# A change to a kernel

A Trainium2 kernel in raw Bass. Each change is traced through the code before it is run; then its result is given, and at the end why.

## The inputs

From the reference program:

~~~python
D_MODEL = 1024
BATCH = 1
SEQ = 512
DEPTH = 1
HEAD_DIM = 64
N_HEADS = D_MODEL // HEAD_DIM
NSA_HEADS = N_HEADS // 2
SWA_HEADS = N_HEADS - NSA_HEADS
NSA_KV = 2
NSA_GROUP = NSA_HEADS // NSA_KV
SWA_KV = 2
SWA_GROUP = SWA_HEADS // SWA_KV
MIX_WIDTH = (NSA_HEADS + SWA_HEADS) * HEAD_DIM
SWA_WINDOW = 128
NSA_WINDOW = 512
CMP_LEN = 32
CMP_STRIDE = 16
CMP_HIDDEN = 256
SLC_BLOCK = 64
SLC_TOPK = 16
NSA_BRANCHES = 3
BAND_QBLOCK = 128
SLC_QCHUNK = 64
D_FF = 2816
CONV_WIDTH = 3
ROPE_THETA = 10000.0
RMS_EPS = 1e-6
NEG = -1e30
BIG = 1e9
IN_SIZES = [
    NSA_HEADS * HEAD_DIM,
    NSA_KV * HEAD_DIM, NSA_KV * HEAD_DIM,
    NSA_KV * HEAD_DIM, NSA_KV * HEAD_DIM,
    NSA_KV * HEAD_DIM, NSA_KV * HEAD_DIM,
    NSA_HEADS * NSA_BRANCHES,
    SWA_HEADS * HEAD_DIM,
    SWA_KV * HEAD_DIM, SWA_KV * HEAD_DIM,
]
IN_WIDTH = int(sum(IN_SIZES))
IN_SPLITS = [int(v) for v in np.cumsum(IN_SIZES)[:-1]]
DEPTH_2 = 2
BLOCK_Q = 128
EPS = 1e-6
NEG_INF = -1e30
def setup_inputs(seed=0):
    out = dict(first_inputs(seed))
    for name, value in second_inputs(seed + 1).items():
        if name != "x":
            out[name + "_2"] = value
    return out
def setup_inputs(seed=0):
    import zlib
    import numpy as np
    out = dict(_drawn_inputs(seed))
    spreads = {}
    factors = {'swa_sinks': 6.745,
     'conv_b': 2.997,
     'l0_mla_q_a_norm_2': 8.0,
     'l0_mla_kv_a_norm_2': 2.849,
     'l0_mla_q_norm_2': 8.0,
     'l0_mla_k_norm_2': 8.0,
     'l1_fox_q_norm_2': 4.805,
     'l1_fox_k_norm_2': 5.897}
    for name, (base, spread) in spreads.items():
        noise = np.random.default_rng([zlib.crc32(name.encode()), seed]).standard_normal(out[name].shape)
        drawn = base * np.exp(spread * noise) if base else spread * noise
        out[name] = __import__('jax').numpy.asarray(drawn.astype(out[name].dtype))
    for name, factor in factors.items():
        out[name] = (out[name] * factor).astype(out[name].dtype)
    return out
~~~

## The kernel

This version passes the check below. Parts that the changes do not touch are left out, as marked.

~~~python
from contextlib import ExitStack
import concourse.bass as bass
from concourse import mybir
P = 128
SEQ = 512
D = 1024
NT = SEQ // P
KD = D // P
DFF = 2816
KF = DFF // P
HD = 64
EPS = 1e-6
# ... lines 13 to 16 left out
QR, KVR, ROPE = 256, 128, 32
MQK = 96
CMP, CMPS = 32, 16
# ... lines 20 to 33 left out
class Order:
    def __init__(self, sem):
        self.sem, self.n, self.base, self.before, self.newest = sem, 0, 0, 0, None
# ... lines 37 to 40 left out
    def done(self, sem, value):
        self.newest = (sem, value)
        return sem, 1
    def latest(self):
        return self.newest
    def enter(self, j, per):
        self.before, self.n = self.n, 0
        self.base = self.before + j * per
    def leave(self, count, per):
        assert self.n == per, f"{self.n} steps in the loop's body"
        self.n, self.base = self.before + count * per, 0
def build(nc, A, out):
# ... lines 53 to 67 left out
    for what in ("tp", "hi", "lo"):
        share("norm", what, [(p, 2 * NT) for p in NORMS])
    share("norm", "sq", [(p, NT if p in WHOLE else 2 * NT) for p in RMS])
    share("norm", "var", [(p, NT) for p in RMS])
    share("norm", "y", [(p, NT) for p in RMS])
    share("norm", "xn", [(p, NT) for p in RMS])
# ... lines 74 to 85 left out
    def at(name, value):
        name, start = shared.get(name, (name, 0))
        return sem(name), value + start
# ... lines 89 to 91 left out
    def bank(b, n=W, at=0, rows=P):
        return ps[0:rows, b * W + at:b * W + at + n]
# ... lines 94 to 104 left out
    band = sb("band", [P, P], BF16)
# ... lines 106 to 130 left out
    xt_hi = sb("xt_hi", [P, KD, SEQ], F32R, lay)
    xt_lo = sb("xt_lo", [P, KD, SEQ], F32R, lay)
# ... lines 133 to 136 left out
    prob_t = sb("prob_t", [P, 2, SEQ], F32, lay)
# ... lines 138 to 145 left out
    x_hold = sb("x_hold", [P, 2 * KD, SEQ], F32, lay)
# ... lines 147 to 197 left out
    turn = sb("turn", [P, NT, ROPE // 2], F32, u)
# ... lines 199 to 215 left out
    phases = {}
    for name, n in (("in1", 5), ("cmp", 2), ("out1", 2), ("up1", 11), ("down1", 6), ("in2", 4), ("mla", 1),
                    ("out2", 2), ("up2", 11), ("down2", 6), ("in3", 7), ("out3", 2), ("up3", 11), ("down3", 6)):
        phases[name] = Phase(name, g, n)
# ... lines 220 to 223 left out
    def sp_slab(e, n, parts):
        if not isinstance(n, int) or n >= 2:
            e.wait_ge(split, 2 * n - 2)
        for off, src in parts:
            k, c = src.shape[1], src.shape[2]
# ... lines 229 to 233 left out
            e.dma_start(dst, src).then_inc(raw_full[n_slot(n)], 32 // len(parts))
# ... lines 235 to 238 left out
    def sp_group(e, grp, slabs, stride=W):
        STRIDE[0] = stride
        for s, parts in enumerate(slabs):
            SLOT[0] = s
            sp_slab(e, 4 * grp + s, parts)
# ... lines 244 to 278 left out
    def _(e):
        ph = phases
# ... lines 281 to 365 left out
    def _(e):
# ... lines 367 to 369 left out
        for m in (causal, strict, band):
# ... lines 371 to 381 left out
        sel(band[:, :], ALU.is_ge, NEG, -1, [[1, P]], -1)
# ... lines 383 to 386 left out
        ph = phases
# ... lines 388 to 450 left out
    def emptied(e, name, plan, i):
        _, _, k, count = plan[i]
        e.wait_ge(*at(f"{name}_tp{k}", count))
# ... lines 454 to 457 left out
    def pe_turn(e, name, plan, c, tok_waits):
# ... lines 459 to 461 left out
        for i, (cc, (off, w, _, _), _, _) in enumerate(plan):
# ... lines 463 to 468 left out
            m.then_inc(sem(f"{name}_tp"), 1)
    def pe_project(e, name, chunks, plan, tok_waits, xt, turn, lag):
        g0 = phases[name].g0
        def tile(c, s, t, n):
            for k in range(2):
                hi, lo = x_model(2 * s + k, t)
                m = mm3(e, bank(EVEN[t], n), hi, lo, w_hi[:, s, k * W:k * W + n], w_lo[:, s, k * W:k * W + n],
                        s == 0 and k == 0, s == 3 and k == 1)
            if s == 3 and t < 3:
                m.then_inc(sem(f"{name}_acc"), 1)
            return m
        def slab_there(c, s):
            e.wait_ge(split, 2 * (4 * (g0 + c) + s + 1))
# ... lines 482 to 488 stand in the diff
                for t in range(3):
                    if s == 0:
                        if t >= NT - lag:
                            turn(t)
                        input_there(t)
                    tile(0, s, t, chunks[0])
                if s == 1:
                    turn(3)
            input_there(3)
            for s in range(4):
                tile(0, s, 3, chunks[0]).then_inc(slab_used, 1)
        for c in range(1, len(chunks)):
            for s in range(4):
                slab_there(c, s)
                for t in range(NT):
                    if s == 0:
                        e.wait_ge(*at(f"{name}_copy", 4 * c - 3 + t))
                    m = tile(c, s, t, chunks[c])
# ... lines 507 to 509 left out
        pe_turn(e, name, plan, len(chunks) - 1, tok_waits(len(chunks) - 1))
    def x_model(k, t):
# ... lines 512 to 529 left out
            return (ODD, EVEN)[c][t]
        return 4 * c + t
    def pe_to_xt(e, name, src, ready, t):
        e.wait_ge(*ready(t))
        for q in range(2):
            i = 2 * t + q
            if i >= 4 and name in ("n1", "x2", "x3"):
                e.wait_ge(*at(f"{name}_lo", i - 3))
            for k in range(4):
# ... lines 539 to 555 stand in the diff
        for i, k in enumerate(kt):
            hi, lo = x_of(k, t)
            m = mm3(e, bank(out_bank(name, c, t)), hi, lo, w_hi[:, s % 4, i * W:(i + 1) * W],
                    w_lo[:, s % 4, i * W:(i + 1) * W], k == 0, k == last)
        if k == last and t < 3:
            m.then_inc(sem(f"{name}_acc"), 1)
        return m
    def pe_slabs(e, name, c, s0, kts, x_of, hid=None):
        phase = phases[name]
        per = phase.groups // 2
        last = DOWN_KTS[-1][-1] if hid else KD - 1
        for s, kt in enumerate(kts, s0):
# ... lines 568 to 570 left out
            for t in range(NT):
                m = slab_tile(e, name, c, s, kt, x_of, last, t)
            m.then_inc(slab_used, 1)
    def pe_tiles(e, name, c, s0, kts, x_of, last, after):
        phase = phases[name]
        per = phase.groups // 2
        for t in range(NT):
            for s, kt in enumerate(kts, s0):
                if t == 0:
                    e.wait_ge(split, 2 * (4 * (per * c + phase.g0) + s) + 2)
                m = slab_tile(e, name, c, s, kt, x_of, last, t)
                if t == 3:
                    m.then_inc(slab_used, 1)
            if after:
                after(t)
# ... lines 586 to 595 stand in the diff
        for c in range(2):
            pe_slabs(e, name, c, 0, DOWN_KTS[:8] if c else DOWN_KTS, x_hidden, up)
        pe_tiles(e, name, 1, 8, DOWN_KTS[8:], x_hidden, KF - 1, pe_after(turn_next, lag))
    OUT_KTS = [(2 * s, 2 * s + 1) for s in range(4)]
    DOWN_KTS = [(2 * s, 2 * s + 1) for s in range(10)] + [(20,), (21,)]
    def pe_up(e, name, xt, turn, lag):
        g0 = phases[name].g0
        def tile(odd, s, j, T):
            for k in range(2):
                kt = 2 * s + k
                m = mm3(e, bank((ODD if odd else EVEN)[j], T.stop - T.start, T.start),
                        w_hi[:, s, k * W + j * P:k * W + (j + 1) * P], w_lo[:, s, k * W + j * P:k * W + (j + 1) * P],
                        xt_hi[:, kt, T], xt_lo[:, kt, T], kt == 0, kt == KD - 1)
            return m
# ... lines 610 to 619 left out
        for T, tiles in ((slice(0, SEQ // 2), 2), (slice(SEQ // 2, SEQ), 4)):
            e.wait_ge(*at(f"{xt}_lo", 2 * tiles))
            for s in range(4):
# ... lines 623 to 629 left out
                    m.then_inc(slab_used, 1)
                elif s == 3:
                    for t in range(NT - lag, NT):
                        turn(t)
        with e.Fori(0, 5) as j:
            chunk(2 * j + 1, 1)
            chunk(2 * j + 2, 0)
    def columns(ap3, hd):
        return lambda kt: (ap3[:, kt, hd * HD:(hd + 1) * HD] if isinstance(hd, int)
# ... lines 639 to 644 stand in the diff
            hh, i = k // 4, 3 - k % 4
            k0, k1 = span(cfg, i)
            n = (k1 - k0) * P
            if k % 4 == 0:
                e.wait_ge(*at(f"{name}_q", 2 * j + (hh + 1)))
            o = bank(k % 4, n)
            e.matmul(o, q_st[0:cfg["dh"], hh, i * P:(i + 1) * P], cfg["k"](2 * j + hh)[:, k0 * P:k1 * P],
                     start=True, stop=False)
            last = k1 - k0 - 1
            if cfg["band"] and i > 0:
                e.matmul(bank(k % 4, P), ident_b[:, :], band[:, :], start=False, stop=False)
            e.matmul(bank(k % 4, P, last * P), ident_b[:, :], cfg["mask"][:, :], start=False, stop=True).then_inc(
                sem(f"{name}_qk"), 1)
        def turn_probs(j, k):
            k0, k1 = span(cfg, 3 - k % 4)
            e.wait_ge(*at(f"{name}_p", 8 * j + (k + 1)))
            for x in range(k1 - k0):
                m = e.transpose(bank(4 + k % 2, P, x * P), prob[:, k % 4, x * P:(x + 1) * P], ident[:, :])
            m.then_inc(sem(f"{name}_tp"), 1)
        def values(j, k):
            k0, k1 = span(cfg, 3 - k % 4)
            v = cfg["v"](2 * j + k // 4)
            e.wait_ge(*at(f"{name}_pt", 8 * j + (k + 1)))
            e.wait_ge(*at(f"{name}_ofree", 8 * j + (k + 1)))
            for x in range(k1 - k0):
                m = e.matmul(bank(6 + k % 2, HD), prob_t[:, k % 2, x * P:(x + 1) * P], v(k0 + x),
                             start=x == 0, stop=x == k1 - k0 - 1)
            m.then_inc(sem(f"{name}_pv"), 1)
        for s, v in cfg["start"]:
# ... lines 674 to 691 stand in the diff
    att = {
        "nsa": dict(name="nsa", iters=8, look=2, dh=HD, band=False, mask=causal,
                    k=lambda hd: heads(kt1, hd // 4 + 2), v=lambda hd: columns(v1, hd // 4),
                    start=[at("cat_fin", NT), at("in1_tpa", 13), at("in1_tpd", 13), at("in1_copy", 20)]),
        "swa": dict(name="swa", iters=4, look=2, dh=HD, band=True, mask=causal,
                    k=lambda hd: heads(kt1, hd // 4 + 6), v=lambda hd: columns(v1, hd // 4 + 4),
                    start=[at("nsa_ofree", 66)]),
        "att2": dict(name="att2", iters=4, look=2, dh=MQK, band=False, mask=causal,
                     k=lambda hd: heads(km, hd), v=lambda hd: columns(v2, hd),
                     start=[at("mla_tpa", 8), at("mla_tpd", 8), at("mla_copy", 16)]),
        "stk": dict(name="stk", iters=4, look=3, dh=HD, band=False, mask=strict,
                    k=lambda hd: heads(ksb, hd), v=lambda hd: columns(v2, hd + 8),
                    start=[at("att2_ofree", 34)]),
        "fox": dict(name="fox", iters=8, look=2, dh=HD + 2, band=False, mask=causal,
# ... lines 706 to 709 left out
    def _(e):
# ... lines 711 to 722 left out
        def turn(name):
            return lambda t: pe_to_xt(e, name, xn_of, xn_ready(name), t)
        tokd = {0: 4, 1: 8, 2: 12, 3: 16, 4: 20}
        pe_project(e, "in1", [n for _, n in IN1], t_plan(T_IN1),
                   lambda c: [at("in1_copy", 4 * c + 4), at("in1_tok", tokd[c])], "n0", turn("n0"), NT)
# ... lines 728 to 730 left out
        g0 = phases["cmp"].g0
# ... lines 732 to 774 left out
        pe_out(e, "out1", "n1_lo", turn("n1"), turn("n3"), 2)
        pe_up(e, "up1", "n3", turn("n3"), 2)
        pe_down(e, "down1", "up1", turn("n5"), 2)
        pe_project(e, "in2", [n for _, n in IN2], t_plan(T_IN2),
                   lambda c: [at("in2_copy", 4 * c + 4)] + [at("in2_tok", 4)] * (c == 0), "n5", turn("n5"), 2)
# ... lines 780 to 782 left out
        gm = phases["mla"].g0
        for c in range(4):
            e.wait_ge(split, 2 * (4 * gm + c + 1))
            n = 384 if c < 2 else W
            for t in range(NT):
                if c > 0:
                    e.wait_ge(*at("mla_copy", 4 * c - 3 + t))
                elif t == 0:
# ... lines 791 to 807 left out
        pe_out(e, "out2", "x2_lo", lambda t: pe_to_xt(e, "x2", lambda t: v2[:, t, :], lambda t: at("stk_ofree", 34), t),
               turn("n6"), 1)
        pe_up(e, "up2", "n6", turn("n6"), 1)
        pe_down(e, "down2", "up2", turn("n7"), 1)
        g3 = phases["in3"].g0
# ... lines 813 to 828 left out
        pe_project(e, "in3", [16] + [W] * 6, plan, tok3_waits, "n7", turn("n7"), 1)
        pe_attend(e, att["fox"])
        pe_out(e, "out3", "x3_lo", lambda t: pe_to_xt(e, "x3", lambda t: v3[:, t, :], lambda t: at("fox_ofree", 66), t),
               turn("n8"), 1)
        pe_up(e, "up3", "n8", turn("n8"), 1)
        pe_down(e, "down3", "up3", None, 0)
    def small_loads(e):
        full = sem("small_full")
        ld = lambda dst, src: e.dma_start(dst, src).then_inc(full, 16)
# ... lines 838 to 844 left out
        for dst, src in ((inv_f, A["inv_freq"]), (sink, A["swa_sinks"][0]), (g_qa, A["l0_mla_q_a_norm_2"]),
# ... lines 846 to 848 left out
            ld(dst[:, :], src.partition_broadcast(P))
        ld(w2_sb[:, :, :, :].rearrange("p k x d -> p (k x) d"),
           A["cmp_w2"][0].rearrange("k (x p) d -> p (k x) d", p=P))
    def act_rstd(e, od, name, k, n, a=0):
        e.wait_ge(*at(f"{name}_var", k))
        e.activation(sq_a[:, a:a + n], var[:, a:a + n], ACT.Ln).then_inc(*od.own())
        e.wait_ge(*od.latest())
        e.activation(rstd[:, a:a + n], sq_a[:, a:a + n], ACT.Exp, scale=-0.5).then_inc(*od.done(*at(f"{name}_y", k)))
    def act_square(e, od, src, n, column, sq, value):
        if od.newest:
            e.wait_ge(*od.latest())
        e.activation(dump[:, 0:n], src, ACT.Square, accum_out=ss[:, column:column + 1]).then_inc(
            *od.done(*at(sq, value)))
    def act_high(e, od, name, t):
        for i in (2 * t, 2 * t + 1):
            q = i % 2
            e.wait_ge(*at(f"{name}_tp", i + 1))
            e.activation(xt_hi[:, 4 * q:4 * q + 4, t * P:(t + 1) * P],
                         bank(turn_bank(name, i)).rearrange("p (k s) -> p k s", k=4), ACT.Copy).then_inc(
                *od.done(*at(f"{name}_hi", i + 1)))
    def act_norm(e, od, name, src, parts, ready, lag):
        for t in range(NT):
            for x in range(parts):
# ... lines 872 to 880 stand in the diff
        return bank(out_bank(name, c, t))
    def out_done(e, name, c, t):
        phase = phases[name]
        tile_done(e, name, c, t, 4 * (phase.g0 + phase.groups // 2 * (c + 1)))
    def act_out(e, od, name, norm, lag):
        post = name in POSTS
        for t in range(NT):
            if post:
                out_done(e, name, 0, t)
                act_square(e, od, out_half(name, 0, t), W, 8 + 2 * t, f"{name}_sq", t + 1)
            elif norm:
                e.wait_ge(*at(f"{name}_res", t + 1))
                act_square(e, od, h[:, t, 0:W], W, 2 * t, f"{norm}_sq", t + 1)
        for t in range(NT if norm else 0):
            if post:
                out_done(e, name, 1, t)
                act_square(e, od, out_half(name, 1, t), W, 9 + 2 * t, f"{name}_sq", NT + t + 1)
                act_rstd(e, od, name, t + 1, 1, 8 + 2 * t)
                e.wait_ge(*at(f"{name}_res", t + 1))
                act_square(e, od, h[:, t, :], D, 2 * t, f"{norm}_sq", t + 1)
# ... lines 901 to 909 stand in the diff
        for i, (cc, (off, w, dst, kind), _, count) in enumerate(plan):
            if cc != c or kind == "d":
                continue
            e.wait_ge(*at(f"{name}_tp", i + 1))
            if kind == "s":
                e.activation(dst[0], bank(ODD[i % 4]), ACT.Copy).then_inc(*od.done(*at(f"{name}_tph", i + 1)))
            else:
                e.activation(dst, bank(ODD[i % 4], W, 0, w), ACT.Copy).then_inc(*od.done(*at(f"{name}_tpa", count)))
    def act_copies(e, od, name, c, ends, copy, plan, uses_tok):
        for t in range(NT):
            tile_done(e, name, c, t, ends)
            if t == 0 and c == 0 and name != "mla":
                e.wait_ge(*at({"in1": "n0", "in2": "n5", "in3": "n7"}[name] + "_tp", 2 * NT))
            if t == 0 and uses_tok:
                before = sum(p[0] < c for p in plan)
                if before:
                    e.wait_ge(*at(f"{name}_tp", before))
            copy(t)
    def act_up(e, od, name, conv_layer):
        g0 = phases[name].g0
        def chunk(gi, even):
            first = isinstance(gi, int) and gi == 0
            for j in range(4):
                if j == 3:
                    e.wait_ge(slab_used, 4 * (gi + g0) + 4)
                elif conv_layer or j < 2:
# ... lines 936 to 945 left out
                elif j < 2:
# ... lines 947 to 953 left out
            for k in range(2):
                src = half_u[:, 2 * k + (0 if conv_layer else 1), :]
                high = hid_tile(hid_hi, 2 * gi + k)
                wait_apart(e, *at(f"{name}_h", 2 * gi + (k + 1)))
                e.activation(high, src, ACT.Copy).then_inc(*od.done(*at(f"{name}_hi", 2 * gi + (k + 1))))
# ... lines 959 to 968 left out
    def steps(e, od, cfg, before, body, per):
        before()
        iters = cfg["iters"]
        with e.Fori(0, iters - 1) as j:
            od.enter(j, per)
            body(j, False)
        od.leave(iters - 1, per)
        body(iters - 1, True)
    def act_attend(e, od, cfg):
        name = cfg["name"]
        def probs(j, k):
            k0, k1 = span(cfg, 3 - k % 4)
            n = (k1 - k0) * P
            c = k % 4
            if cfg["band"]:
                its_sink = column(sink, 2 * j + k // 4)
                wait_apart(e, *at(f"{name}_nm", 8 * j + (k + 1)))
                e.activation(esink[:, c:c + 1], its_sink, ACT.Exp, bias=nmax[:, c:c + 1]).then_inc(*od.own())
            else:
                e.wait_ge(*at(f"{name}_nm", 8 * j + (k + 1)))
# ... lines 989 to 1000 stand in the diff
            n = (4 - k % 4) * P
            e.wait_ge(*at(f"{name}_qk", 8 * j + (k + 1)))
            a = sb_ln[:, k % 4, 0:n]
            e.activation(a, bank(k % 4, n), ACT.Abs).then_inc(*od.own())
            e.wait_ge(*od.latest())
            e.activation(a, a, ACT.Exp, scale=-1.0).then_inc(*od.own())
            e.wait_ge(*od.latest())
            e.activation(a, a, ACT.Ln, bias=1.0).then_inc(*od.done(*at(f"{name}_ln", 8 * j + (k + 1))))
        def probs(j, k):
            n = (4 - k % 4) * P
            e.wait_ge(*at(f"{name}_w", 8 * j + (k + 1)))
            a = prob[:, k % 4, 0:n]
            e.activation(a, a, ACT.Exp).then_inc(*od.done(*at(f"{name}_p", 8 * j + (k + 1))))
        def fin(j, k):
            o = cfg["v"](2 * j + k // 4)(3 - k % 4)
# ... lines 1016 to 1039 stand in the diff
        od = Order(sem("act_own"))
        small_loads(e)
        e.preload_act_table_set(EXP_LN)
        act_norm(e, od, "n0", lambda t: h[:, t, :], 1, lambda t, x: at(f"h_full{t}", 16), 1)
        for k in range(2):
            e.wait_ge(*at("angle", k + 1))
            halves = ((-1.0, 0), (1.0, 1)) if k == 0 else ((1.0, 0), (1.0, 1))
            dst = (m_sin, m_cos)[k]
            for sign, x in halves:
                op = e.activation(dst[:, :, 16 * x:16 * x + 16], red[:, :, :], ACT.Sin, scale=sign)
# ... lines 1050 to 1055 left out
        g0 = phases["in1"].g0
        def copy1(c):
            cp = sem("in1_copy")
            def put(t):
                last = 4 * c + t + 1
                if c in (0, 3):
                    e.activation(tok3[:, t, 0:W], bank(EVEN[t]), ACT.Copy, scale=0.125).then_inc(*od.done(cp, last))
                elif c == 1:
                    e.activation(tok3[:, t, 0:384], bank(EVEN[t], 384), ACT.Copy).then_inc(*od.own())
                    e.activation(v1[:, t, 0:P], bank(EVEN[t], P, 384), ACT.Copy).then_inc(*od.done(cp, last))
                else:
# ... lines 1067 to 1070 left out
                    e.activation(v1[:, t, v_at:v_at + P], bank(EVEN[t], P, P), ACT.Copy).then_inc(*od.done(cp, last))
# ... lines 1072 to 1078 left out
        for kv in range(2):
            e.wait_ge(slab_used, 4 * (phases["cmp"].g0 + kv + 1))
# ... lines 1081 to 1094 left out
        g2 = phases["in2"].g0
        def copy2(c):
            cp = sem("in2_copy")
            def put(t):
                last = 4 * c + t + 1
                if c == 0:
# ... lines 1101 to 1106 left out
                    e.activation(dump[:, QR:QR + KVR], bank(EVEN[t], KVR, QR), ACT.Square,
                                 accum_out=ss[:, 4 + t:5 + t]).then_inc(*od.done(cp, last))
                elif c < 3:
                    e.activation(tok3[:, t, 0:W], bank(EVEN[t]), ACT.Copy, scale=0.125 if c == 1 else 1.0).then_inc(
                        *od.done(cp, last))
                else:
                    e.activation(v2[:, t, W:D], bank(EVEN[t]), ACT.Copy).then_inc(*od.done(cp, last))
            return put
        for c in range(4):
            act_copies(e, od, "in2", c, 4 * (g2 + c + 1), copy2(c), plan, c < 3)
            if c == 0:
                act_rstd(e, od, "in2", 1, 8)
            act_turned(e, od, "in2", plan, c)
        plan = t_plan(T_MLA)
        gm = phases["mla"].g0
        def copy_m(c):
            cp = sem("mla_copy")
            def put(t):
                last = 4 * c + t + 1
                if c < 2:
                    e.activation(tok3[:, t, 0:384], bank(EVEN[t], 384), ACT.Copy).then_inc(*od.done(cp, last))
# ... lines 1128 to 1134 left out
                e.activation(v2[:, t, a:a + 4 * HD].rearrange("p (h d) -> p h d", d=HD), kv[:, :, HD:P],
                             ACT.Copy).then_inc(*od.done(cp, last))
            return put
        for c in range(4):
            act_copies(e, od, "mla", c, 4 * gm + c + 1, copy_m(c), plan, True)
            act_rstd(e, od, "mla", c + 1, 16)
# ... lines 1141 to 1149 left out
        g3 = phases["in3"].g0
        def copy3(c):
            cp = sem("in3_copy")
            def put(t):
                last = 4 * c + t + 1
                if c == 0:
                    e.activation(logf[:, t, :], bank(EVEN[t], 16), ACT.Copy).then_inc(*od.done(cp, last))
                elif c < 5:
                    e.activation(tok3[:, t, :].rearrange("p (h d) -> p h d", d=66)[:, :, 0:HD],
                                 bank(EVEN[t]).rearrange("p (h d) -> p h d", d=HD), ACT.Copy).then_inc(*od.done(cp, last))
                else:
                    e.activation(v3[:, t, (c - 5) * W:(c - 4) * W], bank(EVEN[t]), ACT.Copy).then_inc(*od.done(cp, last))
            return put
        for c in range(7):
# ... lines 1164 to 1170 left out
            elif c < 5:
                act_rstd(e, od, "in3", c, 32)
# ... lines 1173 to 1178 left out
    def dve_refine(e, od, name, k, n, a=0):
# ... lines 1180 to 1187 left out
    def dve_rstd(e, od, name, k, n, count, a=0):
        e.tensor_scalar(var[:, a:a + n], ss[:, a:a + n], 1.0 / count, EPS, ALU.mult, ALU.add).then_inc(
            *od.done(*at(f"{name}_var", k)))
        dve_refine(e, od, name, k, n, a)
    def dve_low(e, od, name, t):
        for i in (2 * t, 2 * t + 1):
            q = i % 2
            e.wait_ge(*at(f"{name}_hi", i + 1))
            hi = xt_hi[:, 4 * q:4 * q + 4, t * P:(t + 1) * P].bitcast(F32)
# ... lines 1197 to 1204 stand in the diff
        else:
            e.wait_ge(*at(f"{name}_sq", t + 1 if name in WHOLE else NT + t + 1))
            if name not in WHOLE:
                e.tensor_tensor(ss[:, a:a + 1], ss[:, a:a + 1], ss[:, a + 1:a + 2], ALU.add).then_inc(*od.own())
                e.wait_ge(*od.latest())
            dve_rstd(e, od, name, t + 1, 1, D, a)
        if t == 0:
            gain_ready(e, gain)
        if t >= 2:
            e.wait_ge(*at(f"{name}_tp", 2 * t - 2))
        for x in range(parts):
            cs = slice(x * D // parts, (x + 1) * D // parts)
            e.scalar_tensor_tensor(out=xn[:, t % 2, cs], in0=src[:, cs], scalar=rstd[:, a + x:a + x + 1],
                                   in1=gains[:, gain % 2, cs], op0=ALU.mult, op1=ALU.mult).then_inc(
# ... lines 1219 to 1227 stand in the diff
        y = scratch[:, :, :]
        if name not in POSTS:
            for t in range(NT):
                out_done(e, name, 0, t)
                e.tensor_tensor(h[:, t, 0:W], out_half(name, 0, t), h[:, t, 0:W], ALU.add).then_inc(
                    *od.done(*at(f"{name}_res", t + 1)))
        for t in range(NT):
            if name in POSTS:
                a = 8 + 2 * t
# ... lines 1237 to 1242 left out
                for c in range(2):
                    e.scalar_tensor_tensor(out=y[:, c, :], in0=out_half(name, c, t), scalar=rstd[:, a:a + 1],
                                           in1=gains[:, post_gain % 2, c * W:(c + 1) * W], op0=ALU.mult,
                                           op1=ALU.mult).then_inc(*od.own())
                e.wait_ge(*od.latest())
                e.tensor_tensor(h[:, t, :], h[:, t, :], y.rearrange("p a b -> p (a b)"), ALU.add).then_inc(
                    *od.done(*at(f"{name}_res", t + 1)))
            else:
                out_done(e, name, 1, t)
# ... lines 1252 to 1260 stand in the diff
        for i, (cc, (off, w, dst, kind), _, count) in enumerate(plan):
            if cc != c or kind == "a":
                continue
            if kind == "s":
                e.wait_ge(*at(f"{name}_tph", i + 1))
                e.tensor_tensor(dst[1], bank(ODD[i % 4]), dst[0].bitcast(F32), ALU.subtract).then_inc(
                    *od.done(*at(f"{name}_tpd", count)))
            else:
                e.wait_ge(*at(f"{name}_tp", i + 1))
# ... lines 1270 to 1281 left out
    def head_norms(e, od, name, c, k, nh, dh, stride, gain, after):
# ... lines 1283 to 1292 left out
        for t in range(NT):
# ... lines 1294 to 1296 left out
            e.tensor_tensor(view(t), view(t), gain[:, 0:dh].unsqueeze(1).broadcast_to([P, nh, dh]), ALU.mult).then_inc(
# ... lines 1298 to 1300 left out
    def dve_up(e, od, name, conv_layer):
        g0 = phases[name].g0
        per = 4 if conv_layer else 0
        def chunk(gi, even):
# ... lines 1305 to 1333 left out
            for k in range(2):
                e.wait_ge(*at(f"{name}_hi", 2 * gi + (k + 1)))
                src = half_u[:, 2 * k + (0 if conv_layer else 1), :]
                e.tensor_tensor(hid_tile(hid_lo, 2 * gi + k), src,
# ... lines 1338 to 1345 left out
        od.newest = at(f"{name}_lo", 22)
    def dve_attend(e, od, cfg, fin_steps, per):
        name = cfg["name"]
        def maxima(j, k):
            k0, k1 = span(cfg, 3 - k % 4)
            c = k % 4
            e.wait_ge(*at(f"{name}_qk", 8 * j + (k + 1)))
            op = e.tensor_reduce(nmax[:, c:c + 1], bank(c, (k1 - k0) * P), AX.X, ALU.max, negate=True)
            if cfg["band"]:
                op.then_inc(*od.own())
                e.wait_ge(*od.latest())
# ... lines 1357 to 1375 stand in the diff
            r = rg[:, k % 2:k % 2 + 1]
            if cfg["band"]:
                e.tensor_tensor(r, den[:, c:c + 1], esink[:, c:c + 1], ALU.add).then_inc(*od.own())
                e.wait_ge(*od.latest())
                e.reciprocal(r, r).then_inc(*od.own())
            else:
                e.reciprocal(r, den[:, c:c + 1]).then_inc(*od.own())
            e.wait_ge(*od.latest())
# ... lines 1384 to 1391 stand in the diff
        def weights(j, k):
            n = (4 - k % 4) * P
            e.wait_ge(*at(f"{name}_ln", 8 * j + (k + 1)))
            sp, r, z = sb_ln[:, k % 4, 0:n], prob[:, k % 4, 0:n], bank(k % 4, n)
            e.scalar_tensor_tensor(out=sp, in0=z, scalar=0.0, in1=sp, op0=ALU.max, op1=ALU.add).then_inc(*od.own())
            e.wait_ge(*od.latest())
            e.tensor_tensor_scan(r[:, ::-1], one[:, 0:1].broadcast_to([P, n]), sp[:, ::-1], 0.0,
                                 ALU.mult, ALU.add).then_inc(*od.own())
# ... lines 1400 to 1416 stand in the diff
        e.sem_inc(sem("up1_h"), 2)
        e.wait_ge(*at("small_full", 16 * SMALLS))
        e.wait_ge(*at("consts", 16))
        e.wait_ge(*at("pre_tp", 1))
        e.tensor_copy(conv[:, :, :].rearrange("p a b -> p (a b)"), bank(7, 8 * KF)).then_inc(*od.own())
        e.tensor_copy(pe_t[:, :, :, :].rearrange("p a b c -> p (a b c)"), bank(6, 4 * CMPS, 0, HD)).then_inc(
            *od.done(*at("pre_out", 1)))
        dve_norm(e, od, "n0", 0, lambda t: h[:, t, :], 1, 1)
        e.tensor_scalar(neg_sink[:, :], sink[:, :], -1.0, None, ALU.mult).then_inc(*od.own())
# ... lines 1426 to 1432 left out
        for k in range(2):
            e.tensor_scalar(turn[:, :, :], ang[:, :, :], 0.15915494309189535, 0.25 * k, ALU.mult, ALU.add).then_inc(
                *od.own())
            e.wait_ge(*od.latest())
            e.tensor_copy(turn_i[:, :, :], turn[:, :, :]).then_inc(*od.own())
            e.wait_ge(*od.latest())
            e.tensor_copy(turn[:, :, :], turn_i[:, :, :]).then_inc(*od.own())
# ... lines 1440 to 1442 left out
            for part, src in ((TWO_PI_HI, ang), (TWO_PI_MID, red), (TWO_PI_LO, red)):
                e.scalar_tensor_tensor(out=red[:, :, :], in0=turn[:, :, :], scalar=-part, in1=src[:, :, :],
# ... lines 1445 to 1470 left out
        for kv in range(2):
            for hd in range(2):
                src = (vct[:, hd, :] if kv else kt1[:, hd, :]).rearrange("d (c s) -> d c s", s=CMPS)
                for par in range(2):
                    for hf in range(2):
                        op = e.tensor_tensor(
                            f_raw[par * HD:(par + 1) * HD, kv, 8 * hf:8 * hf + 8, hd * NCB:(hd + 1) * NCB],
                            src[:, hf:hf + NCB, par::2].rearrange("d c s -> d s c"),
# ... lines 1479 to 1536 left out
        def fin_to(dst):
            def fin(j, k, r, free, value):
                e.tensor_scalar(dst(2 * j + k // 4)(3 - k % 4), bank(6 + k % 2, HD), r, None, ALU.mult).then_inc(
                    *od.done(free, value))
            return fin
# ... lines 1542 to 1573 left out
        for t in range(NT):
            dve_low(e, od, "x2", t)
# ... lines 1576 to 1604 left out
        for t in range(NT):
            dve_low(e, od, "x3", t)
# ... lines 1607 to 1634 left out
~~~

## The check

Each version is built for the chip and then run in the instruction-level simulator with its race detector on. The run must end, and the outputs must be finite and agree with the reference within bounds. A version can fail by a data race, a semaphore race, a deadlock, NaN or inf, wrong values, a read of memory that it has not written, or a refusal by the build. The simulator fills memory that was never written with NaN and refuses most reads of bytes that still belong to an earlier tile.

## Change 1, to the kernel above

~~~diff
--- before.py
+++ after.py
@@ -482,7 +482,7 @@
         def input_there(t):
             e.wait_ge(*at(f"{xt}_lo", 2 * t + 2))
         if lag == NT:
-            first_chunk(e, g0, lambda t: (turn(t), input_there(t)), lambda s, t: tile(0, s, t, chunks[0]))
+            first_chunk(e, g0, turn, input_there, lambda s, t: tile(0, s, t, chunks[0]))
         else:
             for s in range(4):
                 slab_there(0, s)
@@ -539,17 +539,22 @@
                 m = e.transpose(bank(turn_bank(name, i), P, k * P), src(t)[:, (4 * q + k) * P:(4 * q + k + 1) * P],
                                 ident[:, :])
             m.then_inc(sem(f"{name}_tp"), 1)
-    def first_chunk(e, g0, before, tile):
+    def first_chunk(e, g0, before, there, tile):
+        before(0)
         for t in range(2):
-            before(t)
+            before(t + 1)
             for s in range(4):
                 if t == 0:
                     e.wait_ge(split, 2 * (4 * g0 + s) + 2)
+                elif s == 0:
+                    before(NT - 1)
+                if s == 0:
+                    there(t)
                 tile(s, t)
         for s in range(4):
             for t in (2, 3):
                 if s == 0:
-                    before(t)
+                    there(t)
                 m = tile(s, t)
             m.then_inc(slab_used, 1)
     def slab_tile(e, name, c, s, kt, x_of, last, t):
@@ -586,10 +591,9 @@
     def pe_after(turn, lag):
         return (lambda t: turn(t - lag) if t >= lag else None) if turn else None
     def pe_out(e, name, xt, turn_in, turn_next, lag):
-        def before(t):
-            turn_in(t)
+        def there(t):
             e.wait_ge(*at(xt, 2 * t + 2))
-        first_chunk(e, phases[name].g0, before, lambda s, t: slab_tile(e, name, 0, s, OUT_KTS[s], x_model, KD - 1, t))
+        first_chunk(e, phases[name].g0, turn_in, there, lambda s, t: slab_tile(e, name, 0, s, OUT_KTS[s], x_model, KD - 1, t))
         pe_tiles(e, name, 1, 0, OUT_KTS, x_model, KD - 1, pe_after(turn_next, lag))
     def pe_down(e, name, up, turn_next, lag):
         e.wait_ge(*at(f"{up}_h", 20))
@@ -639,6 +643,11 @@
                            else ap3[:, kt, bass.ds(hd * HD, HD)])
     def span(cfg, i):
         return (max(0, i - 1) if cfg["band"] else 0), i + 1
+    def ahead(stage, j, k, last):
+        if k < 8:
+            stage(j, k)
+        elif not last:
+            stage(j + 1, k - 8)
     def pe_attend(e, cfg):
         name, iters, look = cfg["name"], cfg["iters"], cfg["look"]
         def scores(j, k):
@@ -674,18 +683,14 @@
             e.wait_ge(s, v)
         if name == "stk":
             e.sem_inc(sem("stk_pv"), 2)
-        for k in range(look):
+        for k in range(look + 1):
             scores(0, k)
+        turn_probs(0, 0)
         def body(j, last):
-            for k in range(8):
-                if k + look < 8:
-                    scores(j, k + look)
-                elif not last:
-                    scores(j + 1, k + look - 8)
-                turn_probs(j, k)
-                if k > 0:
-                    values(j, k - 1)
-            values(j, 7)
+            for k in range(1, 9):
+                ahead(scores, j, k + look, last)
+                ahead(turn_probs, j, k, last)
+                values(j, k - 1)
         with e.Fori(0, iters - 1) as j:
             body(j, False)
         body(iters - 1, True)
@@ -872,9 +877,9 @@
                 e.wait_ge(*ready(t, x))
                 act_square(e, od, src(t)[:, x * D // parts:(x + 1) * D // parts], D // parts, 2 * t + x,
                            f"{name}_sq", parts * t + x + 1)
-            act_rstd(e, od, name, t + 1, parts, 2 * t)
             if t >= lag:
                 act_high(e, od, name, t - lag)
+            act_rstd(e, od, name, t + 1, parts, 2 * t)
         for t in range(NT - lag, NT):
             act_high(e, od, name, t)
     def out_half(name, c, t):
@@ -901,9 +906,9 @@
             else:
                 e.wait_ge(*at(f"{name}_res", NT + t + 1))
                 act_square(e, od, h[:, t, W:D], W, 2 * t + 1, f"{norm}_sq", NT + t + 1)
-            act_rstd(e, od, norm, t + 1, 1, 2 * t)
             if t >= lag:
                 act_high(e, od, norm, t - lag)
+            act_rstd(e, od, norm, t + 1, 1, 2 * t)
         for t in range(NT - lag, NT) if norm else ():
             act_high(e, od, norm, t)
     def act_turned(e, od, name, plan, c):
@@ -989,12 +994,9 @@
             e.activation(prob[:, c, 0:n], bank(c, n), ACT.Exp, bias=nmax[:, c:c + 1],
                          accum_out=den[:, c:c + 1]).then_inc(*od.done(*at(f"{name}_p", 8 * j + (k + 1))))
         def body(j, last):
-            for k in range(8):
-                if k < 6:
-                    probs(j, k + 2)
-                elif not last:
-                    probs(j + 1, k - 6)
-        steps(e, od, cfg, lambda: (probs(0, 0), probs(0, 1)), body, 8 if cfg["band"] else 0)
+            for k in range(1, 9):
+                ahead(probs, j, k + 2, last)
+        steps(e, od, cfg, lambda: (probs(0, 0), probs(0, 1), probs(0, 2)), body, 8 if cfg["band"] else 0)
     def act_stick(e, od, cfg):
         name = cfg["name"]
         def logs(j, k):
@@ -1016,24 +1018,18 @@
             wait_apart(e, *at(f"{name}_pv", 8 * j + (k + 3)))
             e.activation(o, bank(6 + k % 2, HD), ACT.Copy).then_inc(*od.done(*at(f"{name}_ofree", 8 * j + (k + 3))))
         def body(j, last):
-            for k in range(8):
-                if k < 5:
-                    logs(j, k + 3)
-                elif not last:
-                    logs(j + 1, k - 5)
-                if k < 6:
-                    probs(j, k + 2)
-                elif not last:
-                    probs(j + 1, k - 6)
-                if k > 0:
-                    fin(j, k - 1)
-            fin(j, 7)
+            for k in range(1, 9):
+                ahead(logs, j, k + 3, last)
+                ahead(probs, j, k + 2, last)
+                fin(j, k - 1)
         def before():
             e.sem_inc(*at(f"{name}_ofree", 2))
             for k in range(3):
                 logs(0, k)
             probs(0, 0)
             probs(0, 1)
+            logs(0, 3)
+            probs(0, 2)
         steps(e, od, cfg, before, body, 16)
     @block.scalar
     def _(e):
@@ -1197,8 +1193,10 @@
             e.tensor_tensor(xt_lo[:, 4 * q:4 * q + 4, t * P:(t + 1) * P],
                             bank(turn_bank(name, i)).rearrange("p (k s) -> p k s", k=4), hi, ALU.subtract).then_inc(
                 *od.done(*at(f"{name}_lo", i + 1)))
-    def dve_norm_tile(e, od, name, gain, src, parts, t):
+    def dve_norm_tile(e, od, name, gain, src, parts, t, lag):
         a = 2 * t
+        if t >= lag:
+            dve_low(e, od, name, t - lag)
         if parts == 2:
             e.wait_ge(*at(f"{name}_sq", 2 * t + 2))
             dve_rstd(e, od, name, t + 1, 2, D // 2, a)
@@ -1219,9 +1217,7 @@
                 *(od.done(*at(f"{name}_xn", t + 1)) if x == parts - 1 else od.own()))
     def dve_norm(e, od, name, gain, src, parts, lag):
         for t in range(NT):
-            dve_norm_tile(e, od, name, gain, src(t), parts, t)
-            if t >= lag:
-                dve_low(e, od, name, t - lag)
+            dve_norm_tile(e, od, name, gain, src(t), parts, t, lag)
         for t in range(NT - lag, NT):
             dve_low(e, od, name, t)
     def dve_out(e, od, name, post_gain, norm, gain, lag):
@@ -1252,9 +1248,7 @@
                 e.tensor_tensor(h[:, t, W:D], out_half(name, 1, t), h[:, t, W:D], ALU.add).then_inc(
                     *od.done(*at(f"{name}_res", NT + t + 1)))
             if norm:
-                dve_norm_tile(e, od, norm, gain, h[:, t, :], 1, t)
-                if t >= lag:
-                    dve_low(e, od, norm, t - lag)
+                dve_norm_tile(e, od, norm, gain, h[:, t, :], 1, t, lag)
         for t in range(NT - lag, NT) if norm else ():
             dve_low(e, od, norm, t)
     def dve_turned(e, od, name, plan, c):
@@ -1357,19 +1351,16 @@
                 op = e.tensor_tensor(nmax[:, c:c + 1], nmax[:, c:c + 1], column(neg_sink, 2 * j + k // 4), ALU.min)
             op.then_inc(*od.done(*at(f"{name}_nm", 8 * j + (k + 1))))
         def body(j, last):
-            for k in range(8):
-                if k < 6:
-                    maxima(j, k + 2)
-                elif not last:
-                    maxima(j + 1, k - 6)
-                k0, k1 = span(cfg, 3 - k % 4)
-                n = (k1 - k0) * P
-                e.wait_ge(*at(f"{name}_tp", 8 * j + (k + 1)))
-                e.tensor_copy(prob_t[:, k % 2, 0:n], bank(4 + k % 2, n)).then_inc(
-                    *od.done(*at(f"{name}_pt", 8 * j + (k + 1))))
-                if k > 0:
-                    fin(j, k - 1)
-            fin(j, 7)
+            for k in range(1, 9):
+                ahead(maxima, j, k + 2, last)
+                ahead(turned, j, k, last)
+                fin(j, k - 1)
+        def turned(j, k):
+            k0, k1 = span(cfg, 3 - k % 4)
+            n = (k1 - k0) * P
+            e.wait_ge(*at(f"{name}_tp", 8 * j + (k + 1)))
+            e.tensor_copy(prob_t[:, k % 2, 0:n], bank(4 + k % 2, n)).then_inc(
+                *od.done(*at(f"{name}_pt", 8 * j + (k + 1))))
         def fin(j, k):
             e.wait_ge(*at(f"{name}_pv", 8 * j + (k + 1)))
             c = k % 4
@@ -1384,8 +1375,9 @@
             fin_steps(j, k, r, *at(f"{name}_ofree", 8 * j + (k + 3)))
         def before():
             e.sem_inc(*at(f"{name}_ofree", 2))
-            maxima(0, 0)
-            maxima(0, 1)
+            for k in range(3):
+                maxima(0, k)
+            turned(0, 0)
         steps(e, od, cfg, before, body, per)
     def dve_stick(e, od, cfg):
         name = cfg["name"]
@@ -1400,17 +1392,16 @@
             e.wait_ge(*od.latest())
             e.tensor_tensor(r, z, r, ALU.subtract).then_inc(*od.done(*at(f"{name}_w", 8 * j + (k + 1))))
         def body(j, last):
-            for k in range(8):
-                if k < 6:
-                    weights(j, k + 2)
-                elif not last:
-                    weights(j + 1, k - 6)
-                n = (4 - k % 4) * P
-                e.wait_ge(*at(f"{name}_tp", 8 * j + (k + 1)))
-                e.wait_ge(*at(f"{name}_pv", 8 * j + (k + 1)))
-                e.tensor_copy(prob_t[:, k % 2, 0:n], bank(4 + k % 2, n)).then_inc(
-                    *od.done(*at(f"{name}_pt", 8 * j + (k + 1))))
-        steps(e, od, cfg, lambda: (weights(0, 0), weights(0, 1)), body, 16)
+            for k in range(1, 9):
+                ahead(weights, j, k + 2, last)
+                ahead(turned, j, k, last)
+        def turned(j, k):
+            n = (4 - k % 4) * P
+            e.wait_ge(*at(f"{name}_tp", 8 * j + (k + 1)))
+            e.wait_ge(*at(f"{name}_pv", 8 * j + (k + 1)))
+            e.tensor_copy(prob_t[:, k % 2, 0:n], bank(4 + k % 2, n)).then_inc(
+                *od.done(*at(f"{name}_pt", 8 * j + (k + 1))))
+        steps(e, od, cfg, lambda: (weights(0, 0), weights(0, 1), weights(0, 2), turned(0, 0)), body, 16)
     @block.vector
     def _(e):
         od = Order(sem("dve_own"))
~~~

### Trace

**Step 1. Hunks.**
1. `pe_project`: `first_chunk` now gets `turn` and `input_there` separately.
2. `first_chunk`: transposes issue earlier; touches turn banks, output banks and `_tp`/`_lo`.
3. `pe_out`: same split, with `turn_in` and `there`.
4. New helper `ahead`.
5. `pe_attend`: loop rotated by one; banks 0-3 (scores), 4-5 (transposes), 6-7 (values).
6. `act_norm`, `act_out`: `act_high` moved before `act_rstd`.
7. `act_attend`, `act_stick`: rotated; `prob`, `den`, `esink`, `sb_ln`.
8. `dve_norm_tile`, `dve_norm`, `dve_out`: `dve_low(t - lag)` moved to the front of the tile.
9. `dve_attend`, `dve_stick`: rotated; `nmax`, `prob_t`; copy becomes `turned`.

**Step 2. `first_chunk` order.** The new PE order is turn 0, turn 1, `there(0)`, four tiles of t=0, turn 2, turn 3, `there(1)`, tiles of t=1, then `there(2)`, `there(3)` and the t=2,3 tiles per slab. Each tile still follows its `_lo` wait of 2t+2. The `split` waits stay at t=0, one per s. `m.then_inc(slab_used, 1)` stays on the t=3 tile.

**Step 3. Can an early turn overwrite an output bank, or a tile an unread turn bank?** Turn 1 used to run after tile 0, and turns 2 and 3 after tiles 0 and 1, all into partial sums still accumulating or unread. In the passing kernel those banks must therefore be disjoint. The new order only moves turns ahead of those same tiles, and disjoint banks do not care. Tile 2 used to lie between turns 2 and 3; it now follows both and still follows `there(2)`. No new pair overlaps.

**Step 4. Turn banks against each other.** For `n1`, `x2`, `x3`, `pe_to_xt` waits `_lo` at i-3 for i≥4: i=4 waits 1, i=5 waits 2, i=6 waits 3, i=7 waits 4. Those cover a rotation of four banks. For `n0` there is no such wait, and formerly turn 3 came after the `_lo` 6 wait; now only the `_lo` 2 wait stands before it, besides its own `_xn` 4, which VectorE gives after `dve_low` of tile 2. Would `n0` reuse turn 1's banks? `turn_bank` is left out. A hint comes from `n5` and its like: turns 0 and 1 run in `pe_tiles` while all eight banks hold output, and must use the banks of the tile just freed, which gives two banks per tile and eight distinct ones. The explicit list naming only `n1`, `x2`, `x3` agrees that the other names need no rotation. Nothing printed shows `n0` reusing a bank.

**Step 5. Deadlock in the norm with lag 1 (`n0`).** DVE tile 0 gives xn 1, so PE turn 0 gives `_tp` 2. ACT at t=1 runs square 1, high 0 (needs `_tp` 2), then rstd 1. DVE at t=1 runs low 0 (needs hi 2), then var 2, answered by rstd 1. At t=3 DVE runs low 2, needing hi 6, `_tp` 6, turn 2, xn 3, which is already there; then `e.wait_ge(*at(f"{name}_tp", 2 * t - 2))` needs 4, which is turn 1. PE waiting in turn 3 for xn 4 depends on turns 0 to 2 only, all issued. The chain ends.

**Step 6. Norms after `out` and `down`, lags 1 and 2.** ACT's high(t-lag) needs turn(t-lag), which PE issues after tile t of c=1. That needs xn of tile t-lag, finished by DVE in an earlier trip as lag≥1. In the post case DVE completes `_res` before `dve_low`, and ACT's post rstd precedes its square of h, so neither waits on the other's later step. With `down3`, norm is None and the lag-0 path is skipped.

**Step 7. Is `dump` or `rstd` exposed by the ACT swap?** `act_square` waits `od.latest()`, now the `_y` increment of the Exp instead of `_hi`. That Exp is later on ACT than the last square, and the ScalarE queue is strict FIFO per the Trainium skill's PSUM page; the Exp also waited for `_var`, which DVE computes after that square's `_sq`. `_var` therefore closes it. Inside `act_rstd` the Ln/Exp pair keeps its own wait.

**Step 8. Attention on PE, look 2.** Prologue: scores 0,1,2, transpose 0. Steps: k=1 scores 3, transpose 1, values 0; k=4 scores 6, transpose 4, values 3; k=8 scores(j+1,2), transpose(j+1,0), values(j,7). Only the boundary changes: values(j,7) now follows the two others. Scores index 10 uses bank 2, last read for 6; transpose 6 waited `_p` 8j+7. Transpose index 8 writes bank 4, last copied for 6; values 6 waited `_pt` 8j+7 in step 7. With look 3, scores 11 reuses bank 3 of index 7, and transpose 7 waited `_p` 8j+8. In the last body `ahead` issues nothing at or above 8.

**Step 9. Attention on DVE.** Step 8 is maxima(j+1,2), turned(j+1,0), fin(j,7). `turned` overwrites `prob_t` slot 0, read by values 6; fin 6 in step 7 waited `_pv` 8j+7. `nmax` slot 2 was read by probs 6; turned 7 waited `_tp` 8j+8, beyond it. `den` slot 2 is rewritten by probs 10 after `_nm`, which follows fin 6, whose reciprocal was waited on. `rg` slot reuse is covered by `_pv`, since values waited `_ofree`. The first body trip writes slot 1 of `prob_t`, and slot 2→0 is reached at k=2 after fin 0.

**Step 10. Does the boundary lock up?** Transpose(j+1,0) needs probs(j+1,0), which ACT issues at step 6 and DVE's maxima at step 6, from scores issued at PE step 6. values(j,7) needs turned(j,7), done at step 7. fin(j,7) then has its `_pv`. maxima(j+1,2) needs scores issued first in PE's step 8. No link returns to values(j,7).

**Step 11. `stk`.** ACT prologue: logs 0,1,2, probs 0,1, logs 3, probs 2, matching PE's four scores and DVE's weights 0,1,2 and turned 0. turned 0 waits `_pv` 1, met by `e.sem_inc(sem("stk_pv"), 2)`. At k=8, turned index 8 waits `_pv` 8j+9, meaning values 6, which PE issues in step 7. logs index 11 rewrites `sb_ln` slot 3 after probs 7 waited `_w`. weights 10 rewrites `prob` slot 2 after turned 7 waited `_tp`, past transpose 6. ACT's fin 7 waits `_pv` 8j+10, values 7. All advance.

**Step 12. Counts and names.** Each looping body still holds eight of each stage: logs give 16 own steps, band probs 8, so `assert self.n == per` holds; extra prologue steps fall before `od.enter`. `turned` is defined before `steps` calls it; `ahead` precedes every block. `_q` waits keep their indices, and no operand is new.

**Step 13. Weighing.** No fault was found. The riskiest access is the transpose of turn 3 in `n0`, now ahead of the `_lo` 4 wait in PE's order, with `turn_bank` unprinted; the rotated attention's riskiest write, `prob_t` slot 0, is closed by `e.wait_ge(*at(f"{name}_pv", 8 * j + (k + 1)))` in fin 6. The version is expected to pass; were it to fail, a PSUM race in `n0` would come first.

Verdict before the run: it passes the check (chance of passing: 86 in 100).

### Result

The version passed the check.

## Why change 1 passed

A near version deadlocked:

~~~text
DeadlockException: Deadlock detected!
simulate(): machine quiescent with 39 timeline(s) still parked — deadlock:
  core 0 I-10501: parked on SemWait { wait: SyncWait { sync_type: semaphore, id: 200, ant_name: Some("norm_var"), wait_mode: sem_ge_imm, wait_value: Some(2), wait_reg: None }, receive_overhead_ns: 8 }
  core 0 I-1136: parked on SemWait { wait: SyncWait { sync_type: semaphore, id: 101, ant_name: Some("slab_used"), wait_mode: sem_ge_imm, wait_value: Some(1), wait_reg: None }, receive_overhead_ns: 35 }
[cut]
~~~

From that version to this one:

~~~diff
--- before.py
+++ after.py
@@ -878,7 +878,7 @@
                 act_square(e, od, src(t)[:, x * D // parts:(x + 1) * D // parts], D // parts, 2 * t + x,
                            f"{name}_sq", parts * t + x + 1)
-            act_rstd(e, od, name, t + 1, parts, 2 * t)
             if t >= lag:
                 act_high(e, od, name, t - lag)
+            act_rstd(e, od, name, t + 1, parts, 2 * t)
         for t in range(NT - lag, NT):
             act_high(e, od, name, t)
@@ -907,7 +907,7 @@
                 e.wait_ge(*at(f"{name}_res", NT + t + 1))
                 act_square(e, od, h[:, t, W:D], W, 2 * t + 1, f"{norm}_sq", NT + t + 1)
-            act_rstd(e, od, norm, t + 1, 1, 2 * t)
             if t >= lag:
                 act_high(e, od, norm, t - lag)
+            act_rstd(e, od, norm, t + 1, 1, 2 * t)
         for t in range(NT - lag, NT) if norm else ():
             act_high(e, od, norm, t)
~~~

The place most easily broken is the two-way handshake between ScalarE and VectorE. The change puts `dve_low(e, od, name, t - lag)` at the head of `dve_norm_tile`, ahead of `dve_rstd`, which increments `_var`. VectorE's tile t therefore waits for `_hi` of tile t-lag before it gives `_var` t+1. ScalarE must give that `_hi` without first waiting for that `_var`.

The line that keeps this is `act_high(e, od, name, t - lag)` placed before `act_rstd(e, od, name, t + 1, parts, 2 * t)`.

In the near version `act_rstd` came first. For `n0` (lag 1) at t=1, ScalarE waits at `e.wait_ge(*at(f"{name}_var", k))` with k=2. VectorE waits in `dve_low` for `_hi` 1, and the `act_high` that gives it stands behind the parked `act_rstd`. The message shows a wait on `norm_var` for 2, which fits if `n0` starts at 0 in the shared semaphore (the `share` body is left out). The wait on `slab_used` for 1 is likely downstream: PE lacks xn 2 for turn 1, which VectorE gives only after the parked `dve_low`.

The rule is from the code: each engine stops at its own waits in program order. `act_out` had the same cycle; that loop was not run that far. On a chip the same waits would likely hang (not run).

The trace in hindsight. Step 5 decided it: it runs "square 1, high 0 (needs `_tp` 2), then rstd 1" against "low 0 (needs hi 2), then var 2, answered by rstd 1", which is the order the near version broke. Step 6 follows what high(t-lag) needs in the norms after `out` and `down`, without setting it against the norm's rstd. Neither says that the opposite ScalarE order would lock, and step 13 ranks an `n0` turn bank as riskier.

One clause is false, without effect: step 12 says that "`ahead` precedes every block", but two `def _(e)` bodies are printed above it; it precedes the blocks that call it. 

Step 4 rested on the left-out `turn_bank`, and step 3 inferred disjoint banks from the passing kernel. The result settles, in the simulator only, that `n0`'s early turns 2 and 3 raise no race.

To carry over. When one engine's stage is moved ahead of the increment another engine waits for, check that the other engine's loop issues what the moved stage needs before that wait, at the first trip where the lag applies.
